# A change to a kernel

A Trainium2 kernel in raw Bass. Each change is traced through the code before it is run; then its result is given, and at the end why.

## The inputs

From the reference program:

~~~python
D_MODEL = 2048
BATCH = 1
SEQ = 256
DEPTH = 1
GRID_W = 64
D_MIX = D_MODEL
NH_A = 4
DH_A = D_MIX // 2 // NH_A
W_A = NH_A * DH_A
NH_B = 8
DH_B = (D_MIX - W_A) // NH_B
W_B = NH_B * DH_B
CHUNK = 64
WIN_ROWS_MAX = 8
WIN_COLS = 16
D_FF = ((8 * D_MODEL // 3 + 255) // 256) * 256
CONV_W = 3
N_MOD = 6
N_GATES = 4 * NH_A
IN_SIZES = (W_A, W_A, W_A, W_A, N_GATES, W_B, W_B, W_B)
IN_COLS = sum(IN_SIZES)
IN_SPLITS = tuple(int(s) for s in np.cumsum(IN_SIZES)[:-1])
EPS = 1e-6
HEAD_DIM = 64
A_Q_HEADS = 16
A_KV_HEADS = 4
A_GROUP = A_Q_HEADS // A_KV_HEADS
WINDOW = 128
B_HEADS = 16
BLOCK = 128
D_FF_2 = ((8 * D_MODEL // 3 + 255) // 256) * 256
A_Q_W = A_Q_HEADS * HEAD_DIM
A_KV_W = A_KV_HEADS * HEAD_DIM
B_W = B_HEADS * HEAD_DIM
IN_SPLITS_2 = (A_Q_W, A_KV_W, A_KV_W, B_W, B_W, B_W, D_MODEL, D_MODEL)
IN_WIDTH = sum(IN_SPLITS_2)
IN_OFFSETS = tuple(int(o) for o in np.cumsum(IN_SPLITS_2)[:-1])
_drawn_inputs = setup_inputs
def setup_inputs(seed=0):
    out = dict(first_inputs(seed))
    for name, value in second_inputs(seed + 1).items():
        if name != "x":
            out[name + "_2"] = value
    return out
def setup_inputs(seed=0):
    import zlib
    import numpy as np
    out = dict(_drawn_inputs(seed))
    spreads = {}
    factors = {'g_norm1': 7.778,
     'g_head_a': 8.0,
     'rpb': 8.0,
     'g_norm2': 7.418,
     'conv_b': 8.0,
     'norm_mix_g_2': 5.243,
     'sink_logits_2': 20.412,
     'norm_ffn_g_2': 4.088,
     'norm_final_g_2': 7.626}
    for name, (base, spread) in spreads.items():
        noise = np.random.default_rng([zlib.crc32(name.encode()), seed]).standard_normal(out[name].shape)
        drawn = base * np.exp(spread * noise) if base else spread * noise
        out[name] = __import__('jax').numpy.asarray(drawn.astype(out[name].dtype))
    for name, factor in factors.items():
        out[name] = (out[name] * factor).astype(out[name].dtype)
    return out
~~~

## The kernel

This version passes the check below. Parts that the changes do not touch are left out, as marked.

~~~python
from contextlib import ExitStack
import concourse.bass as bass
from concourse import mybir
F32 = mybir.dt.float32
F32R = mybir.dt.float32r
I32 = mybir.dt.int32
ALU = mybir.AluOpType
ACT = mybir.ActivationFunctionType
AX_X = mybir.AxisListType.X
P = 128
S = 256
ST = S // P
CW = 512
KB = 2
RING = 4
# ... lines 16 to 21 stand in the diff
        self.kts = w.shape[0] // P
        self.nb = self.kts // KB
        self.chunks, self.block0, self.chunk0 = chunks, block0, chunk0
        self.col0, self.col_e, self.col_i, self.rot = col0, col_e, col_i, rot
        assert (2 * self.nb) % RING == 0 and block0 % RING == 0
    def block(self, i, e, j):
        return self.block0 + e * self.nb + j + i * (2 * self.nb)
    def kt(self, j):
        return (j + self.rot) % self.nb * KB
    def slot(self, e, j):
# ... lines 32 to 36 left out
    def chunk(self, i, e):
        return self.chunk0 + e + i * 2
    def bank(self, e):
        return (self.chunk0 + e) % 2
    def col(self, i, e):
        return self.col0 + e * self.col_e + i * self.col_i
def walk(eng, chunks, step, cut=0):
    step(0, 0, True)
    pairs = (chunks - 1) // 2
# ... lines 46 to 52 stand in the diff
                step(i + 1, 0, False, True)
        with eng.Fori(cut, pairs) as i:
            step(i, 1, False)
            step(i + 1, 0, False)
    if chunks % 2 == 0:
        step((chunks - 1) // 2, 1, False)
def walk_unrolled(eng, chunks, step):
    for c in range(chunks):
        step(c // 2, c % 2, c == 0)
def two_blocks(nc, x, c, w_ada, b_ada, g_norm1, w_in, b_gates, g_head_a, rpb, w_out, g_norm2, w_up,
               conv_w, conv_b, w_down, g_final, norm_mix_g_2, w_in_2, sink_logits_2, w_branch_a_2,
               w_branch_b_2, w_out_2, norm_ffn_g_2, w_ffn_in_2, w_ffn_down_2, norm_final_g_2, out):
    D = x.shape[2]
    DT = D // P
    F = w_down.shape[1]
    FT = F // P
    HA = b_gates.shape[1] // 4
    DA = g_head_a.shape[1] // HA
    WA = HA * DA
    HB = rpb.shape[1]
    RR, RC = rpb.shape[2], rpb.shape[3]
    GW = 64
    GR = S // GW
    WC = 16
    DB = WA // HB
    HS, HK, DH = 16, 4, 64
    NJ = GR + 2
    w_ada, w_in, w_out, w_up, w_down = w_ada[0], w_in[0], w_out[0], w_up[0], w_down[0]
# ... lines 81 to 84 left out
    gemms = []
    def gemm(w, chunks, col0=0, col_e=CW, col_i=2 * CW, rot=0):
# ... lines 87 to 91 left out
    g_in_a = gemm(w_in, 3 * WA // CW)
    g_in_b = gemm(w_in, 3 * WA // CW, col0=GATES0 + 4 * HA)
    g_in_o = gemm(w_in, WA // CW, col0=3 * WA)
    g_out = gemm(w_out, D // CW, rot=WA // P // KB)
    g_up = gemm(w_up, 2 * F // CW, col_e=F, col_i=CW)
    g_down = gemm(w_down, D // CW)
    N_QKV2 = HS * DH + 2 * HK * DH + 3 * HS * DH
    g_in2a = gemm(w_in_2, N_QKV2 // CW)
    g_in2b = gemm(w_in_2, 2 * D // CW, col0=N_QKV2)
    g_bra = gemm(w_branch_a_2, D // CW)
    g_brb = gemm(w_branch_b_2, D // CW)
    g_out2 = gemm(w_out_2, D // CW)
    g_up2 = gemm(w_ffn_in_2, 2 * F // CW, col_e=F, col_i=CW)
    g_down2 = gemm(w_ffn_down_2, D // CW)
    ctx = ExitStack()
    def sb(name, shape, dt=F32, scope=ctx):
        return scope.enter_context(nc.sbuf_tensor(name, shape, dt))
# ... lines 109 to 114 stand in the diff
        xres = sb("xres", [P, ST, D])
        h_hi = sb("h_hi", [P, DT, S], F32R)
        h_lo = sb("h_lo", [P, DT, S], F32R)
        gate2 = sb("gate2", [P, D])
        ident = sb("ident", [P, P])
# ... lines 120 to 132 stand in the diff
        wg_hi = sb("wg_hi", [P, DT, P], F32R, scope=s0)
        wg_lo = sb("wg_lo", [P, DT, P], F32R, scope=s0)
        s0.close()
        s1 = ExitStack()
        proj = sb("proj", [P, ST, 7 * WA], scope=s1)
# ... lines 138 to 144 stand in the diff
        flip = sb("flip", [P, P], scope=s1)
# ... lines 146 to 153 stand in the diff
        vrows = proj[0:104, 1, 1536:1536 + 3 * P].rearrange("p (a b) -> p a b", a=3)
        wg = proj[:, 1, 2048:2048 + DT * 4 * HA].rearrange("p (t n) -> p t n", t=DT)
        def gate_columns(w):
            return w[:, :, :].rearrange("p t (y h) -> p t y h", y=4)[:, :, :, 0:HA]
        accf = acc.rearrange("p a b -> p (a b)")
# ... lines 159 to 166 left out
        na_bias = gate2[:, 0:4 * NJ * GW].rearrange(
            "p (b j c) -> p b j c", b=4, j=NJ)
        xt1 = proj[:, :, QB0 + WA:QB0 + 2 * WA].rearrange("p t (b n) -> p b t n", b=2)
# ... lines 170 to 173 left out
        a_hi = sb("a_hi", [P, FT, S], F32R, scope=s2)
        a_lo = sb("a_lo", [P, FT, S], F32R, scope=s2)
        ff = sb("ff", [P, 2, ST, CW], scope=s2)
        hf_ff = ff[:, 0].rearrange("p b (a s) -> p b a s", a=2)
        g4 = ff[:, 1].rearrange("p t (a s) -> p (t a) s", a=2)
        s2.close()
# ... lines 180 to 186 stand in the diff
        m_hi = sb("m_hi", [P, DT, S], F32R, scope=s4)
        m_lo = sb("m_lo", [P, DT, S], F32R, scope=s4)
        s4.close()
        gp = [ctx.enter_context(nc.psum_tensor(f"gp{i}", [P, ST, CW], F32)) for i in range(2)]
        tp = ctx.enter_context(nc.psum_tensor("tp", [P, 4, CW], F32))
        raw_landed = [sem(f"raw_landed{i}") for i in range(RING)]
        hi_ready = sem("hi_ready")
        lo_ready = sem("lo_ready")
# ... lines 195 to 201 stand in the diff
        mod_rows = sem("mod_rows")
        mod_ready = sem("mod_ready")
        x_landed = [sem(f"x_landed{i}") for i in range(ST)]
        vec_landed = sem("vec_landed")
# ... lines 206 to 217 left out
        x_final = sem("x_final")
# ... lines 219 to 228 left out
        dve_chain = sem("dve_chain")
# ... lines 230 to 238 left out
        ml_s = sem("ml_s")
# ... lines 240 to 249 left out
        na_bias_landed = [sem(f"na_bias_landed{i}") for i in range(4)]
# ... lines 251 to 253 left out
        na_s = sem("na_s")
# ... lines 255 to 271 left out
        gain_landed = sem("gain_landed")
        gain_used = sem("gain_used")
        sink_landed = sem("sink_landed")
# ... lines 275 to 279 left out
        sw_max = sem("sw_max")
# ... lines 281 to 292 left out
        sk_suf = sem("sk_suf")
        sk_arg = sem("sk_arg")
        sk_exp = sem("sk_exp")
        sk_a = sem("sk_a")
# ... lines 297 to 303 left out
        PART2 = 4 * DT
        PART2B = PART2 + 6 * 12
        PART2C = PART2B + 2 * 4
        K1 = DT - 4
# ... lines 308 to 313 stand in the diff
        LAG = RING - 1
        SW0 = 7
        SK0 = SW0 + HS + 5
        SK1 = SK0 + 9
        SK_END = SK1 + HS + 5
        assert SK_END + LAG <= g_in2b.chunks * g_in2b.nb
# ... lines 320 to 332 left out
        SW = carve(7424, 64).rearrange("p (b a n) -> p b a n", b=2, a=4)
# ... lines 334 to 357 left out
        def _(sp):
            def load(g, i, e, j):
                b = g.block(i, e, j)
                if not isinstance(b, int) or b >= RING:
                    sp.wait_ge(lo_ready, b - (RING - 1))
# ... lines 363 to 373 stand in the diff
            sp.dma_start(xres[:, 0, :], x[0, 0:P, :]).then_inc(x_landed[0], 16)
            sp.dma_start(xres[:, 1, :], x[0, P:S, :]).then_inc(x_landed[1], 16)
            for k in range(2):
                for p in range(4):
                    sp.dma_start(ada_first[:, 4 * k + p, :],
                                 w_ada[k * P:(k + 1) * P, p * ADA_W:(p + 1) * ADA_W]
                                 ).then_inc(ada1_landed[4 * k + p], 16)
            prime(g_in_a)
            with sp.Fori(1, DT // 2) as i:
                for k in range(2):
                    for p in range(4):
                        sp.wait_ge(ada_summed, i * 8 + (4 * k + p - 7))
# ... lines 386 to 468 stand in the diff
                sp.dma_start(out[0, t * P:(t + 1) * P, q * (D // 2):(q + 1) * (D // 2)],
                             xres[:, t, q * (D // 2):(q + 1) * (D // 2)]).then_inc(out_landed, 16)
            sp.wait_ge(out_landed, 16 * 2 * ST)
        @block.gpsimd
        def _(pool):
# ... lines 474 to 481 left out
            pool.dma_start(accf[0:1, :], b_ada[0:1, 0:2 * D]).then_inc(acc_bias[0], 16)
# ... lines 483 to 485 left out
            with nc.allow_non_contiguous_dma(reason="gate columns"):
                pool.dma_start(wg, w_in.rearrange("(t p) n -> p t n", p=P)[:, :, GATES0:GATES0 + 4 * HA]
                               ).then_inc(wg_landed, 16)
                pool.dma_start(bg[:, :], b_gates[0].rearrange("(y h) -> h y", h=HA)).then_inc(wg_landed, 16)
# ... lines 490 to 500 left out
                                    base=0, pattern=[[-1, P]], channel_multiplier=1
                                    ).then_inc(const_ready, 1)
            link(nc.gpsimd.memset(ga1, 0.0))
            pool.dma_start(ga1[0:1, :], b_ada[0:1, 2 * D:3 * D]).then_inc(acc_bias[1], 16)
# ... lines 505 to 511 stand in the diff
                    pred(v[:, :, 0:GW - WC], ALU.is_ge, NEG, WC // 2 - (GW - 1), [[0, NJ], [1, GW - WC]], 1)
                    right = v[:, :, WC:GW]
# ... lines 514 to 531 stand in the diff
                nd = ND[:, a:a + n]
                link(nc.gpsimd.iota(NDI[:, a:a + n].bitcast(I32), [[1, n]], base=base, channel_multiplier=-1))
                link(nc.gpsimd.tensor_copy(nd, NDI[:, a:a + n].bitcast(I32)))
                pred(nd, ALU.is_ge, NEG, -base, [[-1, n]], 1)
# ... lines 536 to 547 left out
            for h in range(HS):
                pool.wait_ge(sk_exp, h + 1)
                av = AA[:, h % 2].rearrange("p (a b) -> p a b", a=3)[:, 0:3:2, :]
                nc.gpsimd.tensor_tensor(av, av, M2, ALU.mult).then_inc(sk_a, 1)
            def step_b(i, e, first):
                for t in range(ST):
                    pool.wait_ge(drained[t], g_brb.chunk(i, e) + 1)
                    m = gates2[:, t, bass.ds(g_brb.col(i, e), CW)]
# ... lines 556 to 561 stand in the diff
            def split(g, i, e, j):
                b, s = g.block(i, e, j), g.slot(e, j)
                act.wait_ge(raw_landed[s], 16 * (g.turn(i, e, j) + 1))
                if not isinstance(b, int) or b >= RING:
# ... lines 566 to 570 left out
            def stream(g, drain, side=None, each=None, nxt=None, tail=None, unrolled=False):
                def step(i, e, first):
                    for j in range(g.nb):
                        if not (first and j < RING):
                            split(g, i, e, j)
                        if j == RING - 1 and not first:
                            drain(i if e else i - 1, 1 - e)
                        if each:
                            each(i, e, j, first)
                    if side and not first and e == 0:
                        side(i - 1)
                (walk_unrolled if unrolled else walk)(act, g.chunks, step)
                if nxt:
                    prime(nxt, range(RING - 1 if tail else RING))
                if tail:
                    chunk_done(g, (g.chunks - 1) // 2, (g.chunks - 1) % 2)
                    tail()
                    prime(nxt, (RING - 1,))
                drain((g.chunks - 1) // 2, (g.chunks - 1) % 2)
            def chunk_done(g, i, e):
                act.wait_ge(block_used, g.done(i, e))
            def drain_proj(g, dst, col0):
                def drain(i, e):
                    chunk_done(g, i, e)
                    nc.scalar.copy(dst[:, 0, bass.ds(col0 + i * 2 * CW + e * CW, CW)], gp[g.bank(e)][:, 0, :]
                                   ).then_inc(drained[0], 1)
                return drain
            def square(n, c, x_ready):
                for t in range(ST):
# ... lines 600 to 605 left out
                    nc.scalar.activation(junk[:, :], xres[:, t, c * CW:(c + 1) * CW], ACT.Square,
                                         accum_out=ssq[:, t, c:c + 1]).then_inc(sq_ready, 1)
            def root(n):
                act.wait_ge(ms_ready, n + 1)
                nc.scalar.activation(stat[:, 4:6], stat[:, 2:4], ACT.Sqrt).then_inc(rms_ready, 1)
            def added(g, c, done0):
                return lambda t: act.wait_ge(x_final, done0 + ST * c + t + 1)
            def drained_to(g, c):
                return lambda t: act.wait_ge(drained[t], g.chunk0 + c + 1)
            def high(full0, base, src):
                for kp in range(NP8):
                    act.wait_ge(h_full, full0 + kp + 1)
                    nc.scalar.copy(h_hi[:, 2 * kp:2 * kp + 2, :], src[:, kp % 2]).then_inc(h_high, 1)
            def high_direct(base, kps, dst, scale=None):
                for kp in kps:
                    act.wait_ge(xt_ready, base + kp + 1)
                    src = tp[:, kp % 4, :].rearrange("p (a s) -> p a s", a=2)
# ... lines 623 to 630 left out
            def rows(tile, r, vec, landed=vec_landed):
                n = vec.shape[0] // P
                act.dma_start(vrows[r:r + n, tile, :], vec.rearrange("(t p) -> t p", p=P)
                               ).then_inc(landed, 16)
# ... lines 635 to 667 left out
            def mlstm(k):
# ... lines 669 to 684 left out
                if part == 2:
                    act.wait_ge(ml_arg, h + 1)
                    act.wait_ge(gc_ready, 1)
                    for a, n, t, q in ((0, 256, 0, 0), (256, 128, 1, 0), (384, 128, 0, 2), (512, 256, 1, 2)):
                        nc.scalar.activation(ml_e[:, a:a + n], ml_e[:, a:a + n], ACT.Exp,
                                             bias=gcol[:, t, q, h:h + 1]).then_inc(ml_exp, 1)
# ... lines 691 to 703 left out
            def neighbours(k):
# ... lines 705 to 710 left out
                if 0 <= n < HB:
# ... lines 712 to 714 left out
                    for t in range(ST):
                        nc.scalar.activation(na_sc[:, n % 2, t], tp[:, 1, t * S:(t + 1) * S], ACT.Exp,
                                             bias=nst[:, n % 2, 0, t:t + 1],
# ... lines 718 to 784 left out
            def early(n, base, x_ready, scale):
                def each(i, e, j, first):
                    c_ = 2 * i + e - 1
                    if j == 7 and not first:
                        square(n, c_, x_ready(c_))
                        high_direct(base, (2 * c_, 2 * c_ + 1), h_hi, scale)
                return each
# ... lines 792 to 822 left out
            def mixers(k):
# ... lines 824 to 828 left out
                if SW0 <= k < SK0:
                    h = k - SW0
                    if h < HS:
# ... lines 832 to 834 left out
                        for t, (a, n) in enumerate(((0, P), (P, S))):
                            nc.scalar.activation(SC[:, h % 2, a:a + n], SC[:, h % 2, a:a + n], ACT.Exp,
                                                 bias=SW[:, h % 2, 1, t:t + 1],
                                                 accum_out=SW[:, h % 2, 2, t:t + 1])
                        nc.scalar.activation(SW[:, h % 2, 3, 0:2], SW[:, h % 2, 1, 0:2], ACT.Exp,
                                             bias=sink[:, h:h + 1]).then_inc(sw_exp, 1)
# ... lines 841 to 850 left out
                if SK0 <= k < SK0 + 8:
                    n = k - SK0
                    act.wait_ge(q2_t, 6 + n + 1)
                    src = tp[:, n % 4, :].rearrange("p (a s) -> p a s", a=2)
# ... lines 855 to 929 left out
            xs = xres[:, 1, 0:D // 2]
            nc.scalar.activation(xs, xs, ACT.Identity, scale=rstd[:, 5, 1:2]).then_inc(half_out[2], 1)
        @block.tensor
        def _(pe):
            mm = nc.tensor.matmul
            def stream(g, hi, lo, kt0, ready, side=None, each=None, unrolled=False):
                def step(i, e, first):
                    if not (first and g.chunk0 < 2):
                        for t in range(ST):
                            pe.wait_ge(drained[t], g.chunk(i, e) - 1)
                    for j in range(g.nb):
                        pe.wait_ge(lo_ready, g.block(i, e, j) + 1)
                        if first:
                            ready(j)
                        s = g.slot(e, j)
                        for k in range(KB):
                            kt, n = g.kt(j) + k, j * KB + k
                            for t in range(ST):
                                ps = slice(t * P, (t + 1) * P)
                                o = gp[g.bank(e)][:, t, :]
                                mm(o, hi[:, kt0 + kt, ps], w_hi[:, s, k, :], start=n == 0, stop=False)
                                mm(o, hi[:, kt0 + kt, ps], w_lo[:, s, k, :], start=False, stop=False)
                                last = mm(o, lo[:, kt0 + kt, ps], w_hi[:, s, k, :], start=False,
                                          stop=n == g.kts - 1)
                        last.then_inc(block_used, 1)
                        if side and e == 0 and not first and j == 2:
                            side(i - 1)
                        if each:
                            each(i, e, j, first)
                (walk_unrolled if unrolled else walk)(pe, g.chunks, step)
# ... lines 960 to 1077 left out
            def neighbours(k):
                n = k
                if 0 <= n < HB:
# ... lines 1081 to 1087 left out
                    for q in range(2):
                        for t in range(ST):
                            col = QB0 + q * WA + n * DB
# ... lines 1091 to 1116 left out
                if 0 <= n < HB:
# ... lines 1118 to 1120 left out
                    for kk in range(ST):
                        col = QB0 + 2 * WA + n * DB
# ... lines 1123 to 1157 left out
            def early(base, x_ready):
                def each(i, e, j, first):
                    c_ = 2 * i + e - 1
                    if j == 3 and not first:
                        transpose_in(base, (2 * c_, 2 * c_ + 1), xres, 0, x_ready(c_))
                return each
# ... lines 1164 to 1190 left out
            def mixers(k):
                if k < 6:
# ... lines 1193 to 1200 left out
                    for a in range(2):
                        for t in range(ST):
                            src = (proj2[:, t, QA2 + (2 * n + a) * P:QA2 + (2 * n + a + 1) * P] if n < 4 else
# ... lines 1204 to 1232 left out
                if SK0 <= k < SK0 + 8:
# ... lines 1234 to 1238 left out
                    col = (QS2 if n < 4 else KS2) + 2 * (n % 4) * P
# ... lines 1240 to 1293 left out
        def _(dve):
# ... lines 1295 to 1304 left out
            def stream(g, drain, side=None, each=None, before=None, nxt=None, tail=None, early=None,
                       unrolled=False):
                def step(i, e, first, extra=False):
                    for j in range(g.nb):
                        if before:
                            before(i, e, j, first)
                        if not (first and j < RING):
                            split(g, i, e, j)
                        if j == RING - 1 and not first:
                            drain(i if e else i - 1, 1 - e)
                        if each:
                            each(i, e, j, first)
                        if early and (first or extra):
                            early(i, e, j, first)
                    if side and not first and e == 0:
                        side(i - 1)
                if unrolled:
                    walk_unrolled(dve, g.chunks, step)
                else:
                    walk(dve, g.chunks, step, CUT if early else 0)
                if nxt:
                    prime(nxt, range(RING - 1 if tail else RING))
                if tail:
                    tail()
                    prime(nxt, (RING - 1,))
                drain((g.chunks - 1) // 2, (g.chunks - 1) % 2)
# ... lines 1331 to 1369 left out
            def low_direct(base, kps, hi, lo, scale=None):
                for kp in kps:
                    dve.wait_ge(h_high, base + kp + 1)
                    src = tp[:, kp % 4, :].rearrange("p (a s) -> p a s", a=2)
# ... lines 1374 to 1386 left out
            def add_ada(a, ring, k, dst):
                V.scalar_tensor_tensor(dst, ring, c_act[:, bass.ds(k, 1)], dst, ALU.mult, ALU.add
                                       ).then_inc(ada_summed, 1)
            dve.wait_ge(silu_ready, 1)
            dve.wait_ge(acc_bias[0], 16)
            def ada_part1(i, k2, peeled):
                for p in range(4):
                    dve.wait_ge(ada1_landed[4 * k2 + p], i * 16 + 16)
                    if not (peeled and k2 == 0):
                        dve.wait_ge(ada_summed, i * 8 + (4 * k2 + p - 3))
# ... lines 1397 to 1417 left out
            V.memset(stat[:, 8:9], 0.0).then_inc(mod_ready, 1)
            handover(0, HB_NORM0, hf, mod[:, 1, :], mod[:, 0, :])
            def ada2(k0):
                def each(i, e, j, first):
                    if first and k0 == 0:
                        if j in (2, 3):
                            return
                        j -= 2 if j > 3 else 0
# ... lines 1426 to 1432 stand in the diff
                        if j == 2:
# ... lines 1434 to 1440 stand in the diff
                def hook(i, e, j, first):
                    k = (2 * i + e) * g.nb + j - LAG
                    if k >= 0:
                        part(k)
# ... lines 1445 to 1447 left out
            def mlstm_before(k):
# ... lines 1449 to 1457 left out
                if k >= ML0 and h < HA and part == 2:
                    dve.wait_ge(ml_s, h + 1)
# ... lines 1460 to 1466 left out
            def mlstm_after(k):
# ... lines 1468 to 1474 left out
                if k == 2:
# ... lines 1476 to 1478 left out
                    V.tensor_tensor(fg, ga_t[:, 0:2, :], ga_t[:, 2:4, :], ALU.add).then_inc(gm_ready, 1)
# ... lines 1480 to 1504 left out
                if k == ML0 + HA * ML_H:
                    dve.wait_ge(ml_sq, 2 * HA)
# ... lines 1507 to 1512 left out
            stream(g_in_b, drain_proj(g_in_b, proj, QB0), each=in_b_each, before=at(g_in_b, mlstm_before),
                   nxt=g_in_o, unrolled=True)
            def neighbours_before(k):
                n = k - 1
                if 0 <= n < HB:
                    dve.wait_ge(na_s, n + 1)
# ... lines 1519 to 1529 left out
            def na_low():
                for kp in range(4):
                    sl = slice(HB + 2 * kp, HB + 2 * kp + 2)
                    dve.wait_ge(na_hi, kp + 1)
                    V.tensor_tensor(h_lo[:, sl, :].rearrange("p a (t s) -> p a t s", t=2), na_out(kp),
                                    h_hi[:, sl, :].bitcast(F32).rearrange("p a (t s) -> p a t s", t=2),
# ... lines 1536 to 1546 stand in the diff
            dve.wait_ge(ml_rms, 1)
            link(V.reciprocal(hcol[:, 2, :], hcol[:, 2, :]))
            for t in range(ST):
                dve.wait_ge(ml_rms, 2 + t)
                for h in range(HA):
                    ht = proj[:, t, h * DA:(h + 1) * DA]
                    last = V.scalar_tensor_tensor(ht, ht, hcol[:, 2, 2 * h + t:2 * h + t + 1],
# ... lines 1554 to 1556 left out
            def drain_gated(g, gate, buf, done0):
                def drain(i, e):
                    chunk_done(g, i, e)
                    c_ = 2 * i + e
                    if c_ >= 2:
                        dve.wait_ge(x_final, done0 + 2 * (c_ - 1))
                    for t in range(ST):
                        V.tensor_tensor(buf[:, e, t, :], gp[g.bank(e)][:, t, :], gate[:, bass.ds(g.col(i, e), CW)],
                                        ALU.mult).then_inc(drained[t], 1)
                return drain
            def spread(dst, b0):
                for b in range(2):
                    V.tensor_copy(dst[:, b * 2 * CW:(b + 1) * 2 * CW],
                                  tp[:, 2 * b:2 * b + 2, :].rearrange("p t n -> p (t n)")).then_inc(mod_ready, 1)
                dve.wait_ge(mod_ready, b0 + 2)
            def out_each(i, e, j, first):
                c_ = 2 * i + e
                if first and j == 4:
# ... lines 1575 to 1583 stand in the diff
                if c_ == 3 and j == 7:
                    dve.wait_ge(mod_sum, 4)
                    V.tensor_copy(srow[:, :], tp[0:2 * DT, 3, 0:P]).then_inc(mod_rows, 1)
            stream(g_out, drain_gated(g_out, ga1, xt1, 0), each=out_each, nxt=g_up)
            dve.wait_ge(mod_sum, 5)
            mod_columns(1, "g2")
            V.memset(stat[:, 9:10], 0.0).then_inc(mod_ready, 1)
# ... lines 1591 to 1593 left out
            def drain_g(i, e):
                if e == 1:
                    chunk_done(g_up, i, e)
                    for t in range(ST):
                        dve.wait_ge(drained[t], g_up.chunk(i, e))
                        V.tensor_copy(ff[:, 1, t, :], gp[g_up.bank(e)][:, t, :]).then_inc(drained[t], 1)
            gt = tp[:, 2:4, :].rearrange("p b (a s) -> p (b a) s", a=2)
            ut = tp[:, 0:2, :].rearrange("p b (a s) -> p (b a) s", a=2)
            def conv(i, half):
                def col(tile, r, f):
                    return vcol[:, tile, bass.ds(i * 4 + (r + f), 1)]
# ... lines 1605 to 1609 left out
                for f in fs:
                    dve.wait_ge(ff_conv, i * 12 + (n0 + f % 2 + 1))
                    V.scalar_tensor_tensor(g4[:, f, 1:S], gt[:, f, 0:S - 1], col(1, 0, f), g4[:, f, 1:S],
                                           ALU.mult, ALU.add).then_inc(ff_conv, 1)
                for f in fs:
                    dve.wait_ge(ff_conv, i * 12 + (n0 + f % 2 + 3))
                    V.scalar_tensor_tensor(g4[:, f, 0:S - 1], gt[:, f, 1:S], col(2, 0, f), g4[:, f, 0:S - 1],
                                           ALU.mult, ALU.add).then_inc(ff_conv, 1)
# ... lines 1618 to 1627 left out
            def glu_parts(i):
                dve.wait_ge(ff_hi, i + 1)
                V.tensor_tensor(a_lo[:, bass.ds(i * 4, 4), :], g4, a_hi[:, bass.ds(i * 4, 4), :].bitcast(F32),
                                ALU.subtract).then_inc(ff_lo, 1)
                dve.wait_ge(ff_lo, i + 1)
            def ada3(i, e, j, first):
                if first:
                    n = 4
# ... lines 1636 to 1645 stand in the diff
                        dve.wait_ge(acc_bias[2], 16)
                    else:
                        dve.wait_ge(ada_summed, a - 1)
                    add_ada(a, ada_ring[:, j % 2, :], k, gate2[:, (j % 2) * ADA_W:(j % 2 + 1) * ADA_W])
            stream(g_up, drain_g, each=conv_each, early=ada3, nxt=g_down)
            gain2 = vcol[:, 0, VC["gfin"]:VC["gfin"] + DT]
            gain3 = vcol[:, 0, VC["ffng"]:VC["ffng"] + DT]
            def early(base, scale):
                def each(i, e, j, first):
                    c_ = 2 * i + e - 1
                    if j == 7 and not first:
                        low_direct(base, (2 * c_, 2 * c_ + 1), h_hi, h_lo, scale)
                return each
# ... lines 1659 to 1671 left out
            stream(g_down, drain_gated(g_down, gate2, ff, ST * g_out.chunks), each=down_each, nxt=g_in2a)
            low_direct(HB_NORM2, (6, 7), h_hi, h_lo, gain2)
            def between(i, e, j, first):
                if first:
                    if j == 4:
                        norm_stats(2)
                        dve.wait_ge(gain_landed, 16)
# ... lines 1679 to 1686 left out
            def scaled_drain(g, dst, rows):
                def drain(i, e):
# ... lines 1689 to 1691 left out
                    V.tensor_scalar(dst[:, 1, bass.ds(i * 2 * CW + e * CW, CW)], gp[g.bank(e)][:, 1, :],
                                    rows[:, 1:2], None, ALU.mult).then_inc(drained[1], 1)
                return drain
            stream(g_in2a, scaled_drain(g_in2a, proj2, rows2), each=between, nxt=g_in2b)
            ka = proj2[:, :, KA2:KA2 + HK * DH].rearrange("p t (g d) -> p t g d", g=HK)
            dve.wait_ge(drained[0], g_in2b.chunk0)
            dve.wait_ge(drained[1], g_in2b.chunk0)
# ... lines 1699 to 1701 left out
            last.then_inc(kdup_ready, 1)
            def mixers_before(k):
                if SW0 <= k < SK0:
                    h = k - SW0
                    if h < HS:
                        sw = SW[:, h % 2]
                        dve.wait_ge(sw_s, h + 1)
                        dve.wait_ge(sw_bias, h + 1)
                        if h >= 2:
                            dve.wait_ge(sw_ptm, h - 1)
                        link(V.scalar_tensor_tensor(SC[:, h % 2], tp[:, h % 2, 0:SW_N], DH ** -0.5,
                                                    TB[:, h % 2], ALU.mult, ALU.add))
                        V.tensor_reduce(sw[:, 0, 0:1], SC[:, h % 2, 0:P], AX_X, ALU.max)
                        link(V.tensor_reduce(sw[:, 0, 1:2], SC[:, h % 2, P:SW_N], AX_X, ALU.max))
                        V.tensor_scalar(sw[:, 1, 0:2], sw[:, 0, 0:2], sink[:, h:h + 1], -1.0, ALU.max, ALU.mult
                                        ).then_inc(sw_max, 1)
                if SK1 <= k < SK_END:
                    h = k - SK1 - 2
                    if 0 <= h < HS:
                        dve.wait_ge(sk_suf, h + 1)
                        V.tensor_tensor(LB[:, h % 2], LB[:, h % 2], tp[:, 2, 0:SW_N], ALU.subtract
                                        ).then_inc(sk_arg, 1)
            def mixers_after(k):
# ... lines 1725 to 1735 left out
                if SK1 <= k < SK_END:
                    h = k - SK1
                    if h < HS:
# ... lines 1739 to 1743 left out
                        if h >= 2:
                            dve.wait_ge(sk_suf, h - 1)
# ... lines 1746 to 1757 left out
            stream(g_in2b, scaled_drain(g_in2b, gates2, rows2), each=at(g_in2b, mixers_after),
                   before=at(g_in2b, mixers_before), nxt=g_bra, tail=mixed_low, unrolled=True)
            def drain_branch(g, col0):
                def drain(i, e):
                    chunk_done(g, i, e)
                    for t in range(ST):
                        dve.wait_ge(sig_ready, i * 2 * ST + (ST * (g.chunk0 - g_bra.chunk0 + e) + t + 1))
                        gate = gates2[:, t, bass.ds(col0 + g.col(i, e), CW)]
                        V.tensor_tensor(gate, gp[g.bank(e)][:, t, :], gate, ALU.mult).then_inc(drained[t], 1)
                return drain
            stream(g_bra, drain_branch(g_bra, 0), nxt=g_brb)
            stream(g_brb, drain_branch(g_brb, D), nxt=g_out2)
            low_direct(HB_MERGE, range(NP8), m_hi, m_lo)
            def drain_add(g):
                def drain(i, e):
                    chunk_done(g, i, e)
                    for t in range(ST):
                        xs = xres[:, t, bass.ds(g.col(i, e), CW)]
                        V.tensor_tensor(xs, gp[g.bank(e)][:, t, :], xs, ALU.add).then_inc(drained[t], 1)
                return drain
            stream(g_out2, drain_add(g_out2), each=early(HB_NORM3, gain3), nxt=g_up2)
# ... lines 1779 to 1796 left out
            def gain(c_):
                for t in range(ST):
                    dve.wait_ge(sq_ready, 4 * ST * 5 + ST * c_ + t + 1)
                    xs = xres[:, t, c_ * CW:(c_ + 1) * CW]
# ... lines 1801 to 1813 left out
            for n in (0, 1, 3):
                xs = xres[:, n // 2, (n % 2) * (D // 2):(n % 2 + 1) * (D // 2)]
# ... lines 1816 to 1837 left out
~~~

## The check

Each version is built for the chip and then run in the instruction-level simulator with its race detector on. The run must end, and the outputs must be finite and agree with the reference within bounds. A version can fail by a data race, a semaphore race, a deadlock, NaN or inf, wrong values, a read of memory that it has not written, or a refusal by the build. The simulator fills memory that was never written with NaN and refuses most reads of bytes that still belong to an earlier tile.

## Change 1, to the kernel above

~~~diff
--- before.py
+++ after.py
@@ -16,6 +16,7 @@
 NEG = -1e30
 EPS = 1e-6
 ADA_W = 1024
+AR = 3
 class Gemm:
     def __init__(self, w, chunks, block0, chunk0, col0, col_e, col_i, rot):
         self.w = w.rearrange("(t p) n -> p t n", p=P)
@@ -46,7 +47,7 @@
     if pairs == 1:
         step(0, 1, False)
         step(1, 0, False)
-    else:
+    elif pairs:
         if cut:
             with eng.Fori(0, cut) as i:
                 step(i, 1, False, True)
@@ -109,6 +110,13 @@
     def sem(name):
         return ctx.enter_context(nc.semaphore(name))
     with ctx:
+        stat = sb("stat", [P, 16])
+        rstd = sb("rstd", [P, 6, ST])
+        rows2 = sb("rows2", [P, ST])
+        ssq = sb("ssq", [P, ST, 4])
+        c_act = sb("c_act", [P, DT])
+        hcol = sb("hcol", [P, 3, 8])
+        bg = sb("bg", [HA, 4])
         raw = sb("raw", [P, RING, KB, CW])
         w_hi = sb("w_hi", [P, RING, KB, CW], F32R)
         w_lo = sb("w_lo", [P, RING, KB, CW], F32R)
@@ -120,13 +128,9 @@
         ones = sb("ones", [P, P])
         diag = sb("diag", [P, ST, P])
         vcol = sb("vcol", [P, 3, 104])
-        stat = sb("stat", [P, 16])
-        rstd = sb("rstd", [P, 6, ST])
-        rows2 = sb("rows2", [P, ST])
-        ssq = sb("ssq", [P, ST, 4])
         junk = sb("junk", [P, CW])
         mod = sb("mod", [P, 4, DT])
-        c_act = sb("c_act", [P, DT])
+        sb("to_line", [P, 8])
         VC = {"c": 0, "g1": 16, "g2": 32, "mixg": 48, "ffng": 64, "ghead": 80, "gfin": 88}
         s0 = ExitStack()
         sb("before_wg", [P, 2 * 7 * WA - 2 * DT * P], scope=s0)
@@ -138,7 +142,7 @@
         ada_sum = sb("ada_sum", [P, 6, ADA_W], scope=s1)
         ga1 = ada_sum[:, 0:2, :].rearrange("p a b -> p (a b)")
         acc = ada_sum[:, 2:6, :]
-        ada_ring = sb("ada_ring", [P, 2, ADA_W], scope=s1)
+        ada_ring = sb("ada_ring", [P, AR, ADA_W], scope=s1)
         sel = sb("sel", [HA, HA, P], scope=s1)
         pick = sb("pick", [P, 4 * DT - 1], scope=s1)
         srow = sb("srow", [2 * DT, P], scope=s1)
@@ -146,8 +150,6 @@
         mask_f = sb("mask_f", [P, S], scope=s1)
         mask_b = sb("mask_b", [P, S], scope=s1)
         gcol = sb("gcol", [P, ST, 4, HA], scope=s1)
-        bg = sb("bg", [HA, 4], scope=s1)
-        hcol = sb("hcol", [P, 3, 8], scope=s1)
         nst = sb("nst", [P, 2, 3, 2], scope=s1)
         ada_first = proj[:, :, :].rearrange("p a b -> p (a b)")[:, 0:8 * ADA_W].rearrange(
             "p (s n) -> p s n", s=8)
@@ -180,7 +182,7 @@
         s3 = ExitStack()
         proj2 = sb("proj2", [P, ST, N_QKV2], scope=s3)
         gates2 = sb("gates2", [P, ST, 2 * D], scope=s3)
-        tmp = sb("tmp", [P, 7680], scope=s3)
+        tmp = sb("tmp", [P, 7488], scope=s3)
         sink = sb("sink", [P, HS], scope=s3)
         s3.close()
         s4 = ExitStack()
@@ -195,7 +197,7 @@
         block_used = sem("block_used")
         drained = [sem(f"drained{i}") for i in range(ST)]
         ada1_landed = [sem(f"ada1_landed{i}") for i in range(8)]
-        ada_landed = [sem(f"ada_landed{i}") for i in range(2)]
+        ada_landed = [sem(f"ada_landed{i}") for i in range(AR)]
         ada_summed = sem("ada_summed")
         acc_bias = [sem(f"acc_bias{i}") for i in range(4)]
         mod_sum = sem("mod_sum")
@@ -308,6 +310,13 @@
         CUT = DT // 2 - 1
         PART3 = PART2 + 6 * DT
         ADA_N = PART3 + 2 * DT
+        def ada_slot(a):
+            return (a - PART2) % AR if a < PART3 else (a - PART3) % 2
+        def ada_count(a):
+            if a < PART3:
+                return 16 * ((a - PART2) // AR + 1)
+            return 16 * ((PART3 - PART2) // AR + (a - PART3) // 2 + 1)
+        assert (PART3 - PART2) % AR == 0 and 6 % AR == 0
         NP8 = DT // 2
         HB_NORM0, HB_ML, HB_NORM1, HB_NORM2 = 0, NP8, NP8 + 4, 2 * NP8 + 4
         HB_MERGE, HB_NORM3 = 3 * NP8 + 4, 4 * NP8 + 4
@@ -363,11 +372,6 @@
                 s = g.slot(e, j)
                 sp.dma_start(raw[:, s], g.w[:, g.kt(j):g.kt(j) + KB, bass.ds(g.col(i, e), CW)]
                              ).then_inc(raw_landed[s], 16)
-            def ada(a, slot, k, col):
-                if not isinstance(a, int) or a >= PART2 + 2:
-                    sp.wait_ge(ada_summed, a - 1)
-                sp.dma_start(ada_ring[:, slot, :], w_ada[bass.ds(k * P, P), bass.ds(col, ADA_W)]
-                             ).then_inc(ada_landed[slot], 16)
             def prime(g):
                 for j in range(RING):
                     load(g, 0, 0, j)
@@ -386,83 +390,16 @@
                         sp.dma_start(ada_first[:, 4 * k + p, :],
                                      w_ada[bass.ds(i * 2 * P + k * P, P), p * ADA_W:(p + 1) * ADA_W]
                                      ).then_inc(ada1_landed[4 * k + p], 16)
-            def stream(g, side=None, nxt=None, early=None, unrolled=False):
-                def step(i, e, first, extra=False):
+            def stream(g, nxt=None):
+                def step(i, e, first):
                     for j in range(g.nb):
                         if not (first and j < RING):
                             load(g, i, e, j)
-                        if side:
-                            side(i, e, j)
-                        if early and (first or extra):
-                            early(i, e, j)
-                if unrolled:
-                    walk_unrolled(sp, g.chunks, step)
-                else:
-                    walk(sp, g.chunks, step, CUT if early else 0)
+                walk(sp, g.chunks, step)
                 if nxt:
                     prime(nxt)
-            def ada_in(k0):
-                def side(i, e, j):
-                    if k0 == 0 and isinstance(i, int) and i + e == 0:
-                        for m in (j,) if j < 2 else (2, 3, 4, 5) if j == 7 else ():
-                            ada(PART2 + m, m % 2, 0, 2 * D + m * ADA_W)
-                    elif j < 6:
-                        ada(i * 12 + (PART2 + 6 * (k0 + e) + j), j % 2, i * 2 + (k0 + e), 2 * D + j * ADA_W)
-                return side
-            def ada_out(i, e, j):
-                c_ = 2 * i + e
-                for m in ((j,) if j < 4 else ()) if c_ else {6: (0, 1), 7: (2, 3)}.get(j, ()):
-                    ada(PART2C + 4 * c_ + m, m % 2, K1 + c_, 2 * D + (m + 2) * ADA_W)
-            def ada_up(i, e, j):
-                if isinstance(i, int) and i + e == 0:
-                    for m in (j,) if j < 2 else (2, 3) if j == 7 else ():
-                        ada(PART3 + m, m % 2, m // 2, 5 * D + (m % 2) * ADA_W)
-                elif j < 2:
-                    ada(i * 4 + (PART3 + 2 + 2 * e + j), j, i * 2 + (e + 1), 5 * D + j * ADA_W)
-            def bias(n):
-                if n < 4:
-                    sp.wait_ge(ml_s, HA)
-                else:
-                    sp.wait_ge(na_s, n - 3)
-                for a in range(2):
-                    src = bass.AP(tensor=rpb.tensor, offset=rpb.offset + n * RR * RC
-                                  + (RR // 2 - 2 - a) * RC + RC // 2 - (GW - 1),
-                                  ap=[[1, GW], [RC, NJ], [1, GW]])
-                    sp.dma_start(na_bias[a * GW:(a + 1) * GW, n % 4], src
-                                 ).then_inc(na_bias_landed[n % 4], 16)
-            def biases(i, e, j):
-                k = (2 * i + e) * g_in_o.nb + j
-                if j < 4:
-                    n = 4 * e + j
-                    ada(PART2B + n, n % 2, K1 + n // 2, 2 * D + (n % 2) * ADA_W)
-                if k == 0:
-                    for n in range(4):
-                        bias(n)
-                if 6 <= k < 6 + HB - 4:
-                    bias(k - 2)
-            assert g_in_a.chunks == g_in_b.chunks == 6
-            stream(g_in_a, ada_in(0), g_in_b)
-            stream(g_in_b, ada_in(g_in_a.chunks), g_in_o)
-            stream(g_in_o, biases, g_out, unrolled=True)
-            stream(g_out, ada_out, g_up)
-            stream(g_up, None, g_down, early=ada_up)
-            stream(g_down, None, g_in2a)
-            sp.wait_ge(drained[1], g_down.chunk0 + g_down.chunks)
-            sp.dma_start(gate2[:, :], bass.AP(tensor=g_final.tensor, offset=g_final.offset,
-                                              ap=[[0, P], [1, D]])).then_inc(gain_landed, 16)
-            sp.wait_ge(x_final, 2 * (g_out.chunks + g_down.chunks))
-            sp.dma_start(sink[:, :], bass.AP(tensor=sink_logits_2.tensor, offset=sink_logits_2.offset,
-                                             ap=[[0, P], [1, HS]])).then_inc(sink_landed, 16)
-            stream(g_in2a, None, g_in2b)
-            stream(g_in2b, None, g_bra)
-            stream(g_bra, None, g_brb)
-            stream(g_brb, None, g_out2)
-            sp.wait_ge(sk_a, HS)
-            sp.wait_ge(sk_suf, HS)
-            sp.dma_start(gate2[:, :], bass.AP(tensor=norm_final_g_2.tensor, offset=norm_final_g_2.offset,
-                                              ap=[[0, P], [1, D]])).then_inc(gain_landed, 16)
-            stream(g_out2, None, g_up2)
-            stream(g_up2, None, g_down2)
+            for g, nxt in zip(gemms, gemms[1:]):
+                stream(g, nxt)
             stream(g_down2)
             for t, q in ((0, 0), (1, 0), (0, 1), (1, 1)):
                 sp.wait_ge(half_out[2 * t + q], 1)
@@ -505,7 +442,36 @@
             pool.wait_ge(mod_ready, 1)
             link(nc.gpsimd.memset(acc, 0.0))
             pool.dma_start(accf[0:1, :], b_ada[0:1, 3 * D:5 * D]).then_inc(acc_bias[3], 16)
-            for n in range(HB):
+            def ada(a, k, col):
+                if a >= PART3 + 2:
+                    pool.wait_ge(ada_summed, a - 1)
+                elif a >= PART3:
+                    pool.wait_ge(ada_summed, PART3)
+                elif a >= PART2 + AR:
+                    pool.wait_ge(ada_summed, a - AR + 1)
+                s = ada_slot(a)
+                pool.dma_start(ada_ring[:, s, :], w_ada[k * P:(k + 1) * P, col:col + ADA_W]
+                               ).then_inc(ada_landed[s], 16)
+            def ada_cols(k):
+                for j in range(6):
+                    ada(PART2 + 6 * k + j, k, 2 * D + j * ADA_W)
+            def ada_gate(n):
+                ada(PART2B + n, K1 + n // 2, 2 * D + (n % 2) * ADA_W)
+            def ada_mod(c_, ms):
+                for m in ms:
+                    ada(PART2C + 4 * c_ + m, K1 + c_, 2 * D + (m + 2) * ADA_W)
+            def bias(n):
+                if n < 4:
+                    pool.wait_ge(ml_s, HA)
+                else:
+                    pool.wait_ge(na_s, n - 3)
+                for a in range(2):
+                    src = bass.AP(tensor=rpb.tensor, offset=rpb.offset + n * RR * RC
+                                  + (RR // 2 - 2 - a) * RC + RC // 2 - (GW - 1),
+                                  ap=[[1, GW], [RC, NJ], [1, GW]])
+                    pool.dma_start(na_bias[a * GW:(a + 1) * GW, n % 4], src
+                                   ).then_inc(na_bias_landed[n % 4], 16)
+            def window(n):
                 pool.wait_ge(na_bias_landed[n % 4], 32 * (n // 4 + 1))
                 for a in range(2):
                     v = na_bias[a * GW:(a + 1) * GW, n % 4]
@@ -514,18 +480,56 @@
                     nc.gpsimd.affine_select(out=right, in_=right, compare_op=ALU.is_ge, fill=NEG,
                                             base=GW - 1 + WC // 2 - 1 - WC, pattern=[[0, NJ], [-1, GW - WC]],
                                             channel_multiplier=-1).then_inc(na_bias_ready, 1)
+            def add_x(g, buf, c_):
+                for t in range(ST):
+                    pool.wait_ge(drained[t], g.chunk0 + c_ + 1)
+                    xs = xres[:, t, c_ * CW:(c_ + 1) * CW]
+                    nc.gpsimd.tensor_tensor(xs, xs, buf[:, c_ % 2, t, :], ALU.add).then_inc(x_final, 1)
+            for k in range(K1 - 1):
+                ada_cols(k)
+            for n in range(4):
+                bias(n)
+            ada_cols(K1 - 1)
+            for n in range(3):
+                ada_gate(n)
+            for n in range(4):
+                window(n)
+            ada_gate(3)
+            bias(4)
+            ada_gate(4)
+            bias(5)
+            window(4)
+            ada_gate(5)
+            bias(6)
+            window(5)
+            bias(7)
+            ada_gate(6)
+            window(6)
+            window(7)
+            ada_gate(7)
             pool.wait_ge(na_s, HB)
             link(nc.gpsimd.memset(gate2[:, :], 0.0))
             pool.dma_start(gate2[0:1, :], b_ada[0:1, 5 * D:6 * D]).then_inc(acc_bias[2], 16)
-            def add_x(g, buf):
-                def step(i, e, first):
-                    for t in range(ST):
-                        pool.wait_ge(drained[t], g.chunk(i, e) + 1)
-                        xs = xres[:, t, bass.ds(g.col(i, e), CW)]
-                        nc.gpsimd.tensor_tensor(xs, xs, buf[:, e, t, :], ALU.add).then_inc(x_final, 1)
-                walk(pool, g.chunks, step)
-            add_x(g_out, xt1)
-            add_x(g_down, ff)
+            ada_mod(0, range(4))
+            ada_mod(1, range(4))
+            ada_mod(2, range(3))
+            add_x(g_out, xt1, 0)
+            ada_mod(2, (3,))
+            ada_mod(3, range(3))
+            add_x(g_out, xt1, 1)
+            ada_mod(3, (3,))
+            add_x(g_out, xt1, 2)
+            add_x(g_out, xt1, 3)
+            for k in range(DT):
+                for j in range(2):
+                    ada(PART3 + 2 * k + j, k, 5 * D + j * ADA_W)
+            for c_ in range(g_down.chunks):
+                add_x(g_down, ff, c_)
+            pool.wait_ge(drained[1], g_down.chunk0 + g_down.chunks)
+            pool.dma_start(gate2[:, :], bass.AP(tensor=g_final.tensor, offset=g_final.offset,
+                                                ap=[[0, P], [1, D]])).then_inc(gain_landed, 16)
+            pool.dma_start(sink[:, :], bass.AP(tensor=sink_logits_2.tensor, offset=sink_logits_2.offset,
+                                               ap=[[0, P], [1, HS]])).then_inc(sink_landed, 16)
             pool.wait_ge(gain_used, ST)
             for a, base in ((0, 0), (P, -P)):
                 n = P if a == 0 else S
@@ -556,6 +560,10 @@
                     nc.gpsimd.tensor_tensor(m, m, gates2[:, t, bass.ds(D + g_brb.col(i, e), CW)],
                                             ALU.add).then_inc(merged, 1)
             walk(pool, g_brb.chunks, step_b)
+            pool.wait_ge(sk_a, HS)
+            pool.wait_ge(sk_suf, HS)
+            pool.dma_start(gate2[:, :], bass.AP(tensor=norm_final_g_2.tensor, offset=norm_final_g_2.offset,
+                                                ap=[[0, P], [1, D]])).then_inc(gain_landed, 16)
         @block.scalar
         def _(act):
             link = chain(act_chain, act)
@@ -1426,7 +1434,8 @@
                     if j >= 6:
                         return
                     a = i * 12 + (PART2 + 6 * (k0 + e) + j)
-                    dve.wait_ge(ada_landed[j % 2], i * 96 + 16 * (3 * (k0 + e) + j // 2 + 1))
+                    a0 = PART2 + 6 * (k0 + e) + j
+                    dve.wait_ge(ada_landed[ada_slot(a0)], i * (12 // AR * 16) + ada_count(a0))
                     if first and k0 == 0:
                         if j == 0:
                             dve.wait_ge(acc_bias[1], 16)
@@ -1434,7 +1443,7 @@
                             dve.wait_ge(acc_bias[3], 16)
                     else:
                         dve.wait_ge(ada_summed, a - 5)
-                    add_ada(a, ada_ring[:, j % 2, :], i * 2 + (k0 + e), ada_sum[:, j, :])
+                    add_ada(a, ada_ring[:, ada_slot(a0), :], i * 2 + (k0 + e), ada_sum[:, j, :])
                 return each
             stream(g_in_a, drain_proj(g_in_a, proj, 0), each=ada2(0), nxt=g_in_b)
             def at(g, part):
@@ -1536,11 +1545,11 @@
                                     ALU.subtract).then_inc(na_lo, 1)
             na_after = at(g_in_o, neighbours_after)
             def in_o_each(i, e, j, first):
-                if j < 4:
-                    n = 4 * e + j
-                    dve.wait_ge(ada_landed[n % 2], 16 * (3 * K1 + n // 2 + 1))
+                if j % 2:
+                    n = (e * g_in_o.nb + j) // 2
+                    dve.wait_ge(ada_landed[ada_slot(PART2B + n)], ada_count(PART2B + n))
                     dve.wait_ge(ada_summed, PART2B + n - (1 if n >= 2 else 5))
-                    add_ada(None, ada_ring[:, n % 2, :], K1 + n // 2, ada_sum[:, n % 2, :])
+                    add_ada(None, ada_ring[:, ada_slot(PART2B + n), :], K1 + n // 2, ada_sum[:, n % 2, :])
                 na_after(i, e, j, first)
             stream(g_in_o, drain_proj(g_in_o, proj, 3 * WA), each=in_o_each,
                    before=at(g_in_o, neighbours_before), nxt=g_out, tail=na_low, unrolled=True)
@@ -1575,9 +1584,10 @@
                     low_direct(HB_ML, range(4), h_hi, h_lo, vcol[:, 0, VC["ghead"]:VC["ghead"] + 8])
                 m = j if c_ else j - 4
                 if 0 <= m < 4:
-                    dve.wait_ge(ada_landed[m % 2], 16 * (3 * K1 + 4 + 2 * c_ + m // 2 + 1))
+                    a = PART2C + 4 * c_ + m
+                    dve.wait_ge(ada_landed[ada_slot(a)], ada_count(a))
                     dve.wait_ge(ada_summed, PART2C + 4 * c_ + m - (3 if c_ else 11))
-                    add_ada(None, ada_ring[:, m % 2, :], K1 + c_, acc[:, m, :])
+                    add_ada(None, ada_ring[:, ada_slot(a), :], K1 + c_, acc[:, m, :])
                 if c_ == 1 and j == 1:
                     dve.wait_ge(mod_sum, 3)
                     spread(ga1, 1)
@@ -1636,10 +1646,11 @@
                     if j in (2, 3):
                         return
                     j -= 2 if j > 3 else 0
-                    a, k, landed = PART3 + j, j // 2, 16 * (3 * DT + j // 2 + 1)
+                    a, k, landed = PART3 + j, j // 2, ada_count(PART3 + j)
                 else:
                     n = 2
-                    a, k, landed = i * 4 + (PART3 + 2 + 2 * e + j), i * 2 + (e + 1), i * 32 + 16 * (3 * DT + e + 2)
+                    a, k, landed = (i * 4 + (PART3 + 2 + 2 * e + j), i * 2 + (e + 1),
+                                    i * 32 + ada_count(PART3 + 2 + 2 * e))
                 if j < n:
                     dve.wait_ge(ada_landed[j % 2], landed)
                     if first and j < 2:
~~~

### Trace

1. Hunks in order.
- `AR = 3` is added; `walk` skips both loops when `pairs` is 0.
- Seven small tensors move ahead of `raw`, `hcol` and `bg` leaving scope s1; the pad `to_line` is new.
- `ada_ring` grows from 2 to 3 slots of 1024 words; `tmp` shrinks from 7680 to 7488.
- `ada_landed` becomes three semaphores, with helpers `ada_slot` and `ada_count`.
- SP keeps only the weight streams. The `w_ada`, `rpb`, `g_final`, sink and `norm_final_g_2` loads move to the pool queue, interleaved with `window`, `add_x` and waits.
- DVE's `ada2`, `in_o_each`, `out_each` and `ada3` use the new slots and counts; gate adds move to odd j.

2. `walk`. `g_in_o` has 1024/512 = 2 chunks, so `pairs` = 0: step(0,0), then step(0,1). `g_up` has F = 5632, 22 chunks, `pairs` = 10; SP no longer cuts at 7, which leaves the load order alone. The zip follows the declaration order, which is the old call order (the append is in left-out lines).

3. Space in words. Persistent: six tensors of 4096 = 24576, `gate2` 2048, `ident`+`ones`+`diag` 512, `vcol` 312, `junk` 512, `mod` 64, small ones 82, pad 8: 28114. s1: 14336+6144+3072+512+63+128+128+512+32+12 = 24939. s2: 24576. s3: 9216+8192+7488+16 = 24912. The peak is 28114+24939 = 53053 words = 212212 bytes, against about 208 KiB. The old peak was 28078+25104 = 53182 words = 212728 bytes. Rounding to 32 bytes adds under 100 bytes. It fits. The carve `SW` ends at 7424+64 = 7488, exactly the new `tmp`; other carves are left out.

4. New aliasing. In the region, `ada_ring` spans 20480..23552. s2 has `a_lo` at 11264..22528, `ff[:,0]` at 22528..23552 and `ff[:,1]` at 23552..24576. Slot 2 therefore lies on `ff[:,0]`, which is `hf_ff`. Does `hf_ff` come alive before slot 2 is finished? The last slot 2 use is a = 159, added at chunk 3, j = 3 of `g_out`. In the old layout `srow` (23103..23231) lay inside `ff[:,0]`, and DVE writes it at `c_ == 3 and j == 7`, later than that add. The `hf_ff` use had to follow `srow`, so it follows slot 2 as well. `sel`, `pick`, `srow` and `flip` now lie under `ff[:,1]`, first written by `drain_g` in `g_up`. `mask_b`, `gcol` and `nst` lie above `ff`. Slots 0 and 1 meet `a_lo` tiles 36 and up, written from i = 9; the part 3 additions end at i = 7. This explains the modulus 2 in part 3. `sink` at 24896 falls on `gcol`, last read in mLSTM, well before the `g_down` drains that the pool waits for.

5. Ring arithmetic. PART2 = 64, PART2B = 136, PART2C = 144, PART3 = 160, ADA_N = 192. Load a reuses the slot of a-3; `wait_ge(ada_summed, a - AR + 1)` asks for a-2, the count after add a-3. Load 67 waits for 65; load 159 for 157. Loads 160 and 161 wait for 160, and load 162 for 161, which is add 160. Each slot has 32 landings before part 3. In `ada2`, 12 % 3 = 0 keeps the slot fixed over i, and i adds 4·16 = 64. In `ada3` the count is 16·(32+e+2)+32i; the last a is 28+162+1 = 191. Only one DMA per slot semaphore is in flight, because the next one waits for the add which waited for the landing. The Trainium skill's DMA page warns of a shared semaphore filled by a later transfer; that cannot occur here.

6. First loads 64..66 have no wait. Ring bytes lie beyond `proj`, hence beyond `wg_hi` and `wg_lo` (s0 totals 14336). No earlier occupant is printed.

7. Pool blocking in `g_in_b`. `bias(0)` waits `ml_s >= 4` before `ada_cols(11)`, whose first add DVE needs at block 40 of 48. Can `ml_s` need a later block? DVE waits for `ml_s` of head h at part 2, and the closing work at `k == ML0 + HA * ML_H` must fit in k ≤ 44. With ML_H = 8, head 3's part 2 is k = ML0+26, block ML0+29, before block 40 when ML0 is at most 10. ML0 and ML_H are left out, so this is open but leans safe. PE would have to be held until after DVE's split of block 40 for a cycle.

8. Pool in `g_in_o`. DVE adds gate n at block 2n+1; PE reaches head n at k = n, its own block n, and ACT and DVE reach k at block k+3. `ada_gate(3)` waits 137 (block 1); `bias(4)` waits `na_s` 1 (block 3); `ada_gate(4)` waits 138 (block 3); `bias(5)` block 4; then `window(4)`, needed by DVE at block 8. `ada_gate(5)` waits 139 (block 5) and `bias(6)` needs block 5; `window(5)` is needed by DVE at block 9. `ada_gate(6)` waits 140, gate 3 at block 7; `window(6)` is needed by DVE at block 10. `ada_gate(7)` waits 141, block 9, used at 15. No cycle. `bias(4)` overwrites head 0's slot only after `na_s` 1, the same guard as SP had.

9. Pool in `g_out`. Load 154 waits 152, DVE's add at chunk 1, j = 3; the drain of chunk 0 comes before that add. `add_x` 0 then follows. Loads 155..158 wait 153..156, the last at chunk 2, j = 3; `add_x` 1 needs the drain in the same step. Load 159 waits 157 (chunk 3, j = 0) and is issued before `add_x` 2. The drain of chunk 2 at chunk 3, j = 3 waits `x_final` 2, given by `add_x` 0; the drain of chunk 3 waits 4, given by `add_x` 1. If PE or ACT waits for chunk c-1's sum at j = 3 of chunk c, DVE reaches the required add without them. No cycle.

10. `g_up` and later. Part 3 loads follow `add_x` 3, and need only DVE adds. `g_down` sums keep their order. The `g_final` load waits for the last drain, which reads `gate2`. The `norm_final_g_2` load keeps `sk_a` and `sk_suf`, and comes after `step_b`, which depends on drains of `g_brb` only; DVE's gain use is after `g_out2`. No transpose is involved, so the pool queue may carry them all; PSUM is untouched.

11. Did SP's old position give `bias(0)` more order than `ml_s`? It also followed weight waits near the end of `g_in_b`. If a later mLSTM part still used `gate2`, an overlap would appear. The carving of mLSTM scratch is left out; the explicit `ml_s` wait reads as the guard for the last user.

12. Weighing. Counts, slots, aliasing and space close. The riskiest new access is slot 2 over `ff[:,0]`, closed by the `srow` copy at j == 7 under the old layout. What remains is the `ml_s` wait placed ahead of `ada_cols(11)`, with a deadlock or a `gate2` race possible but not shown. The forecast is a pass.

Verdict before the run: it passes the check (chance of passing: 77 in 100).

### Result

The version failed with a data race.

~~~text
RaceCondition: Single-core race (core 0)
READ(sink) without proper synchronization with prior op WRITE(sink) that updates sink_landed to 16, but this READ only waited on sink_landed >= 0. The prior op is SDMA packets on SWDGE queue 0 (qPoolDynamic) engines 0,1,2,3,4,5,6,7,8,9,10,11,12,13,14,15 (#151 on engine 0).
Prior Instruction I-2244 :  PL DMACopy out=[dt.float32@sink_set:[[16, 128], [1, 16]]] in=[dt.float32@in_sink_logits_2_dram_set:[[0, 128], [1, 16]]] queue=qPoolDynamic mode=Copy oob_is_err=True cce_op=AluOpType.bypass single_packet=False ant_dge_precooked=False  update:S[sink_landed]+=16
Current Instruction I-15619 : DVE TensorScalarPtr wait:S[dve_chain]>=39 out=[dt.float32@tmp_set+7432:[[7488, 128], [1, 2]]] in=[dt.float32@tmp_set+7424:[[7488, 128], [1, 2]], dt.float32@sink_set:[[16, 128], [1, 1]], -1] op0=AluOpType.max reverse0=False op1=AluOpType.mult reverse1=False apply_transpose=False is_tensor_scalar_addr=False is_scalar_tensor_tensor=False is_tensor_tensor_scan=False negate_second_output=False  update:S[sw_max]++1
~~~

## Trying a fix

DVE's `tensor_scalar` in `mixers_before`, which increments `sw_max`, reads `sink[:, h:h + 1]`, while DVE has not awaited the completion of the pool DMA I-2244 writing `sink`: the read waited for `sink_landed` >= 0, and the DMA brings 16. Before the change SP issued that load ahead of `stream(g_in2a, None, g_in2b)`; later weight loads on its queue likely carried the ordering through `raw_landed`. Moving `pool.dma_start(sink` to the pool queue cut it, because pool's later `sw_bias` shows issue only. A DVE wait for 16 before the first read repairs it. ACT's `sink` bias likely follows through `sw_max`, so DVE is the place. The `norm_final_g_2` load moved likewise; `gain` likely reads `gate2` and needs `gain_landed` 32.

~~~diff
--- before.py
+++ after.py
@@ -1719,4 +1719,5 @@
                         dve.wait_ge(sw_s, h + 1)
                         dve.wait_ge(sw_bias, h + 1)
+                        dve.wait_ge(sink_landed, 16)
                         if h >= 2:
                             dve.wait_ge(sw_ptm, h - 1)
@@ -1808,4 +1809,5 @@
             def gain(c_):
                 for t in range(ST):
+                    dve.wait_ge(gain_landed, 32)
                     dve.wait_ge(sq_ready, 4 * ST * 5 + ST * c_ + t + 1)
                     xs = xres[:, t, c_ * CW:(c_ + 1) * CW]
~~~

The single sink DMA gives `sink_landed` exactly 16 and is issued before the pool work behind `sw_bias`, so the wait orders the read and cannot close a cycle. The two gain loads sum to 32, and the second depends only on mixer and `g_brb` work, all earlier than `gain`. No space is added. The risk is a reader of `gate2` or `sink` in left-out lines, or a later fault that the first hid; a pass is likely. Chance of passing: 83 in 100.

The patched version passed the check.

The run confirms that the wait for `sink_landed` closes the reported race; the patched version was not run on a chip. That wait cures the fault and keeps the load on the pool queue. It is repeated for each head, though the first suffices. The `gain_landed` hunk was not tested alone and rests on left-out lines, so it may repeat a wait. That pool raises `sw_bias`, given as fact, also rests on left-out lines.

## Why change 1 failed

The deciding rule is that a read of bytes a DMA writes needs an order after the landing of the whole transfer, which its full completion count proves; neither its issue nor the landing of an earlier transfer gives one. The Trainium skill's DMA page says that each engine's increment lands only after that engine's earlier writes, across its queues. With both transfers on all 16 engines, the full count of a later weight load therefore likely covered `sink` before the change. On a chip the order is missing too; a stale read is possible yet unlikely, since the read comes many blocks after issue.

The trace in hindsight. Step 10 went wrong. It followed the `g_final` and `norm_final_g_2` loads but never looked for a wait on `sink_landed`, and closed with "so the pool queue may carry them all", which tests legality, not completion order. Step 4 treated only the address of `sink` and the earlier users of those words, not the landing of the load. The removed SP lines showed the load followed directly by `stream(g_in2a, None, g_in2b)`; the printed pool lines after the new DMA show no later landing that DVE needs before the first head.

Step 4 also left out `mask_f`: at words 24383 to 24639 it lies partly under `ff[:,1]`, which ends at 24576. That did not matter here. Nor did it matter that step 1 says SP keeps only the weight streams: SP also keeps the `x` loads, the `ada_first` loads from `w_ada` and the output stores. The space sum of 212212 bytes and the ring counts hold on recount. The `ml_s` concern of step 7 is not what failed; the patched version keeps that order and passes.

To carry over. When a DMA moves to another issuing queue, find every reader of its destination and the semaphore that proves landing for that reader; a cover given by later transfers on the old queue goes away with the move.
